# A change to a kernel

A Trainium2 kernel in raw Bass. Each change is traced through the code before it is run; then its result is given, and at the end why.

## The inputs

From the reference program:

~~~python
D_MODEL = 1024
BATCH = 1
SEQ = 512
DEPTH = 2
HEAD_DIM_ATTN = 64
N_HEADS_SB = 8
N_HEADS_DIL = 8
WIDTH_SB = N_HEADS_SB * HEAD_DIM_ATTN
WIDTH_DIL = N_HEADS_DIL * HEAD_DIM_ATTN
ATTN_WIDTH = WIDTH_SB + WIDTH_DIL
DIL_CONFIGS = ((128, 1), (512, 4), (2048, 16))
Q_BLOCK = 128
NUM_BUCKETS = 32
MAX_DISTANCE = 2048
N_HEADS_MLSTM = 8
HEAD_DIM_MLSTM = D_MODEL // N_HEADS_MLSTM
MLSTM_WIDTH = N_HEADS_MLSTM * HEAD_DIM_MLSTM
MLSTM_CHUNK = 128
CONV_WIDTH = 4
FORGET_BIAS_LO = 3.0
FORGET_BIAS_HI = 6.0
D_FF = 2816
N_EVEN = (DEPTH + 1) // 2
N_ODD = DEPTH // 2
EPS = 1e-6
RMS_EPS = 1e-6
LN_EPS = 1e-5
MIX_WIDTH = D_MODEL
POOL_WIDTH = MIX_WIDTH // 2
POOL_WINDOWS = (2, 4, 8, 16)
POOL_GROUPS = len(POOL_WINDOWS)
POOL_GROUP_DIM = POOL_WIDTH // POOL_GROUPS
SSM_WIDTH = MIX_WIDTH - POOL_WIDTH
SSM_GROUP_DIM = 16
SSM_GROUPS = SSM_WIDTH // SSM_GROUP_DIM
SSM_STATE = 64
DT_MIN = 0.001
DT_MAX = 0.1
CONV_CHANNELS = D_MODEL
CONV_KERNEL = 31
N_EVEN_2 = (DEPTH + 1) // 2
def setup_inputs(seed=0):
    out = dict(first_inputs(seed))
    for name, value in second_inputs(seed + 1).items():
        if name != "x":
            out[name + "_2"] = value
    return out
def setup_inputs(seed=0):
    import zlib
    import numpy as np
    out = dict(_drawn_inputs(seed))
    spreads = {}
    factors = {'mlstm_head_g': 21.919,
     'even_norm_2': 3.741,
     'pool_scale_2': 7.115,
     'ssm_log_dt_2': 41.688,
     'ssm_a_re_2': 64.0,
     'ssm_a_im_2': 37.752,
     'ssm_b_re_2': 55.376,
     'ssm_b_im_2': 50.432,
     'ssm_c_re_2': 54.648,
     'ssm_c_im_2': 51.72,
     'odd_norm_2': 4.361,
     'conv_b_2': 22.722,
     'conv_ln_g_2': 18.569,
     'conv_ln_b_2': 51.012}
    for name, (base, spread) in spreads.items():
        noise = np.random.default_rng([zlib.crc32(name.encode()), seed]).standard_normal(out[name].shape)
        drawn = base * np.exp(spread * noise) if base else spread * noise
        out[name] = jnp.asarray(drawn.astype(out[name].dtype))
    for name, factor in factors.items():
        out[name] = (out[name] * factor).astype(out[name].dtype)
    return out
~~~

## The kernel

This version passes the check below. Parts that the changes do not touch are left out, as marked.

~~~python
from contextlib import ExitStack
import numpy as np
import concourse.bass as bass
from concourse import mybir
F32 = mybir.dt.float32
F32R = mybir.dt.float32r
ALU = mybir.AluOpType
ACT = mybir.ActivationFunctionType
AX = mybir.AxisListType
P = 128
T = 512
D = 1024
KD = D // P
FF = 2816
KF = FF // P
DN = (8, 8, 6)
NB_BUCKETS = 32
RING = 4
SLOT = KD * P
HEADS = 8
EPS_RMS = 1e-6
EPS_LN = 1e-5
CONV_K = 31
PAD = CONV_K - 1
MCONV_K = 4
NSTATE_T = 16
TWO_PI = 6.2831845
ROUND = 12582912.0
NEG = -1e30
STRIP_W = 5 * P
OFF = (0, 512, 896, 1152)
PACKED = 1280
SECTIONS = []
for _name, _kinds in (("ffn0", "f"), ("attn", "a"), ("ffn1", "f"), ("ffn2", "f"), ("mlstm", "m"),
                      ("ffn3", "f"), ("even", "e"), ("odd", "o")):
    SECTIONS += {
        "f": [(_name + ".gu", 2 * KF), (_name + ".dn", len(DN) * KD)],
        "a": [("attn.qk", 16), ("attn.v", 8), ("attn.out", 8)],
        "m": [("mlstm.qk", 16), ("mlstm.v", 8), ("mlstm.o", 8), ("mlstm.out", 8)],
        "e": [("even.in", 16), ("even.glu", 4), ("even.out", 8)],
        "o": [("odd.in", 24), ("odd.out", 8)],
    }[_kinds]
BLK, TILE = {}, {}
_b = _t = 0
for _name, _n in SECTIONS:
    BLK[_name], TILE[_name] = _b, _t
    _b += _n
    _t += KD if _name.endswith(("dn", "glu")) else _n
NBLK = dict(SECTIONS)
BLOCKS = _b
SPLIT = {}
# ... lines 52 to 56 left out
TNO = {}
# ... lines 58 to 61 left out
NORMS = ["ffn0.pre", "ffn0.post", "attn.pre", "attn.post", "ffn1.pre", "ffn1.post", "ffn2.pre", "ffn2.post",
         "mlstm.pre", "mlstm.post", "ffn3.pre", "ffn3.post", "even.pre", "odd.pre", "odd.ln", "final"]
ACC = {n: i for i, n in enumerate(n for n in NORMS if n != "odd.ln")}
ACC_STEPS = KD + 1
PRE = [n for n in NORMS if not n.endswith(("post", "ln"))]
UPD = ["ffn0", "attn", "ffn1", "ffn2", "mlstm", "ffn3", "even", "odd"]
VEC = {}
# ... lines 69 to 72 left out
    VEC[_name] = _c
    _c += _n
NVEC = _c
GCOL = {"ffn0.pre": 0, "ffn0.post": 8, "attn.pre": 16, "attn.post": 24, "ffn1.pre": 32, "ffn1.post": 40,
        "ffn2.pre": 48, "ffn2.post": 56, "mlstm.pre": 64, "mlstm.post": 72, "ffn3.pre": 80, "ffn3.post": 88,
        "even.pre": VEC["even_norm"], "odd.pre": VEC["odd_norm"], "final": VEC["final_norm"]}
C_ID, C_TRI, C_ONE, C_INV = 0, P, 2 * P, 3 * P
NCONST = C_INV + 64
def skewed(scratch):
    w = HEADS * STRIP_W
    return bass.AP(tensor=scratch.tensor, offset=scratch.offset + P - 1,
                   ap=[[w - 1, P], [STRIP_W, HEADS], [1, T]])
def build(nc, x_in, weights, vecs, consts, rel_bias, buckets, w_gates, pool_w, bst, cst, scratch, out):
    ctx = ExitStack()
    with ctx:
        def sem(name):
            return ctx.enter_context(nc.semaphore(name))
        def chunks(ap, n=None):
            return ap.rearrange("p (a n) -> p a n", n=n or T)
        def at(buf, i):
            return buf[:, bass.ds(i, 1), :].rearrange("p a n -> p (a n)")
        base = (nc.sbuf_base + 31) // 32 * 32
        X, XH, XL, HF, MIX = 0, 4096, 8192, 12288, 16384
        RAW = MIX + 24576
        WH, WL = RAW + RING * SLOT, RAW + RING * SLOT + 2 * SLOT
        REST = WL + 2 * SLOT
        def place(name, col, cols, dtype=F32):
            return nc.alloc_sbuf_tensor_at(name + "_sb", [P, cols], dtype, offset=base + 4 * col)
# ... lines 101 to 116 left out
        def sb(name, cols):
            rest[0] += cols
            return place(name, rest[0] - cols, cols)
        cst_sb = sb("consts", NCONST)
        vec = sb("vecs", (NVEC + 7) // 8 * 8)[:, 0:NVEC]
        rstd = sb("rstd", T)
# ... lines 123 to 134 left out
        def region(start, n):
            return mix[:, start:start + n]
# ... lines 137 to 145 left out
        zin = chunks(region(4096, 8 * T))
        cosT = chunks(region(8192, 16 * T))
        sinT = chunks(region(16384, 16 * T))
        gpad = region(0, KD * (T + PAD)).rearrange("p (a n) -> p a n", n=T + PAD)
        cc = chunks(region(4608, KD * T))
        zz = chunks(region(8704, KD * T))
        banks = ctx.enter_context(nc.psum_tensor("banks", [P, 8, T], F32))
        lin = [banks[:, i, :] for i in range(4)]
        ps_n = banks[:, 7, :]
        w_loaded = [sem(f"w_loaded{i}") for i in range(RING)]
        blocks_done = sem("blocks_done")
        tiles_freed = sem("tiles_freed")
        gate_act = sem("gate_act")
        in_loaded = sem("in_loaded")
        squares = sem("squares")
        sumsq_ready = sem("sumsq_ready")
        acc_ready = sem("acc_ready")
        branch_sq = sem("branch_sq")
        gate_scaled = sem("gate_scaled")
        up_scaled = sem("up_scaled")
        g_mul = sem("g_mul")
        std_ready = sem("std_ready")
        rstd_ready = sem("rstd_ready")
        xn_ready = sem("xn_ready")
        scaled = sem("scaled")
        x_ready = sem("x_ready")
        prep = sem("prep")
        prep_act = sem("prep_act")
        prep_pe = sem("prep_pe")
        prep_pool = sem("prep_pool")
        strip_line = sem("strip_line")
        strip_out = sem("strip_out")
        strip_in = sem("strip_in")
        out_done = sem("out_done")
        pool_turn = sem("pool_turn")
        tab = sem("tab")
        w_hi = sem("w_hi")
        w_split = sem("w_split")
        t_ready = sem("t_ready")
        hi_ready = sem("hi_ready")
        h_hi = sem("h_hi")
        h_lo = sem("h_lo")
        a_oh = sem("a_oh")
# ... lines 189 to 254 left out
        o_conv = sem("o_conv")
# ... lines 256 to 259 left out
        o_v = sem("o_v")
# ... lines 261 to 275 left out
        POSTS = ["ffn0", "attn", "ffn1", "ffn2", "mlstm", "ffn3"]
        FREE0 = 4
        def g_of(name, c):
            col = GCOL[name] + c
            return vec[:, col:col + 1]
        def high_part(act, name, s, k=0):
            if isinstance(k, int) and BLK[name] + k + s + 2 >= BLOCKS:
                return
            act.wait_ge(w_loaded[(s + 2) % RING], 16 * (BLK[name] // RING + (s + 2) // RING + 1) + 4 * k)
            act.wait_ge(blocks_done, BLK[name] + s + 1 + k)
            act.activation(wh[:, s % 2, :], raw[:, (s + 2) % RING, :], ACT.Copy).then_inc(w_hi, 1)
        def low_part(pool, name, s, k=0):
            if isinstance(k, int) and BLK[name] + k + s + 2 >= BLOCKS:
                return
            pool.wait_ge(w_hi, BLK[name] + s + 3 + k)
            pool.tensor_tensor(wl[:, s % 2, :], raw[:, (s + 2) % RING, :], wh_f[:, s % 2, :],
                               ALU.subtract).then_inc(w_split, 1)
        def first_parts(eng, low):
            for s in range(2):
                if low:
                    eng.wait_ge(w_hi, s + 1)
                    eng.tensor_tensor(wl[:, s, :], raw[:, s, :], wh_f[:, s, :], ALU.subtract).then_inc(w_split, 1)
                else:
                    eng.wait_ge(w_loaded[s], 16)
                    eng.activation(wh[:, s, :], raw[:, s, :], ACT.Copy).then_inc(w_hi, 1)
        def low_parts(pool, name):
            with pool.Fori(0, NBLK[name] // 4) as i:
                for s in range(4):
                    low_part(pool, name, s, 4 * i)
        def split_high(act, key, n=KD, src=None, order=None):
            for j in range(n):
                c = order[j] if order else j
                act.wait_ge(t_ready, TNO[key] + j + 1)
                act.activation(xh[:, c, :], (hf if src is None else src)[:, c, :], ACT.Copy).then_inc(hi_ready, 1)
        def split_low(pool, key, n=KD, src=None, order=None):
            for j in range(n):
                c = order[j] if order else j
                pool.wait_ge(hi_ready, SPLIT[key] + j + 1)
                pool.tensor_tensor(xl[:, c, :], (hf if src is None else src)[:, c, :], xh_f[:, c, :],
                                   ALU.subtract).then_inc(xn_ready, 1)
        DT, XR, PHI, R_, EM, SER, MASK, E1, SI, S2, CO, NR, NI, KRE, KIM, DEN, TA, TB = range(0, 288, 16)
        NMX, LSUM, RL = 288, 296, 304
        def col(c, n=16):
            return small[:, c:c + n]
# ... lines 320 to 323 left out
        LB = NB_BUCKETS + 1
        def prep_tensor(pe):
            pe.wait_ge(prep, 2)
            for hh in range(HEADS):
                if hh >= 2:
                    pe.wait_ge(prep_act, hh - 1)
                for half in range(2):
                    last = pe.matmul(banks[:, 2 * (hh % 2) + half, 0:320], rb8[0:LB, hh, :],
                                     bk[0:LB, 320 * half:320 * half + 320], start=True, stop=True)
                last.then_inc(prep_pe, 1)
        def prep_scalar(act):
# ... lines 335 to 339 left out
            act.wait_ge(in_loaded, 48)
            act.activation(std[:, 0:1], vec[:, 0:1], ACT.Copy).then_inc(a_w, 1)
            act.activation(std[:, 1:2], vec[:, 0:1], ACT.Copy).then_inc(a_oev, 1)
            act.activation(std[:, 2:3], vec[:, 0:1], ACT.Copy).then_inc(a_oev2, 1)
            act.activation(std[:, 3:4], vec[:, 0:1], ACT.Copy).then_inc(a_tc, 1)
            act.activation(std[:, 4:5], vec[:, 0:1], ACT.Copy).then_inc(m_ebc, 1)
            act.activation(std[:, 5:6], vec[:, 0:1], ACT.Copy).then_inc(m_sqr, 1)
            act.activation(std[:, 6:7], vec[:, 0:1], ACT.Copy).then_inc(s_buc, 1)
            for hh in range(HEADS):
                act.wait_ge(prep_pe, hh + 1)
                act.activation(lines[:, hh, :].rearrange("p (a n) -> p a n", a=2),
                               banks[:, 2 * (hh % 2):2 * (hh % 2) + 2, 0:320], ACT.Copy).then_inc(prep_act, 1)
            act.wait_ge(prep_act, HEADS)
            act.dma_start(scratch, region(0, HEADS * STRIP_W)).then_inc(strip_out, 16)
            act.activation(col(DT), vec[:, VEC["log_dt"]:VEC["log_dt"] + 16], ACT.Exp).then_inc(prep_exp, 1)
            act.wait_ge(strip_out, 16)
            act.wait_ge(prep_x, 1)
            act.activation(col(E1), col(XR), ACT.Exp).then_inc(prep_exp, 1)
            act.activation(col(SI), col(PHI), ACT.Sin, scale=TWO_PI).then_inc(prep_exp, 1)
            act.activation(col(S2), col(PHI), ACT.Sin, scale=TWO_PI / 2).then_inc(prep_exp, 1)
        def prep_vector(dve):
            chain = [0]
            def link(ins):
                chain[0] += 1
                ins.then_inc(prep, 1)
                dve.wait_ge(prep, chain[0])
            link(dve.memset(rb[NB_BUCKETS:LB, :], 1.0))
            dve.wait_ge(strip_line, 64)
            link(dve.tensor_copy(rb8[0:LB, :, :], rb[0:LB, :].unsqueeze(2).to_broadcast([LB, HEADS, P])))
            dve.memset(eps[:, 0:1], EPS_RMS)
            dve.memset(eps[:, 1:2], EPS_LN)
            dve.memset(negones[:, :], -1.0).then_inc(tiles_freed, FREE0)
            dve.memset(rstd[:, 0:1], 0.0).then_inc(a_sadd, 2)
            dve.memset(rstd[:, 1:2], 0.0).then_inc(m_dm, 1)
            dve.memset(rstd[:, 2:3], 0.0).then_inc(m_p, 1)
            dve.memset(rstd[:, 3:4], 0.0).then_inc(m_dn, 1)
            dve.memset(rstd[:, 4:5], 0.0).then_inc(m_hid, 2)
            dve.memset(rstd[:, 5:6], 0.0).then_inc(s_rot, 2)
            dve.memset(rstd[:, 7:8], 0.0).then_inc(a_t, 2)
            dve.memset(rstd[:, 8:9], 0.0).then_inc(conv_act, 2)
            dve.memset(rstd[:, 11:12], 0.0).then_inc(h_lo, 2)
            dve.memset(rstd[:, 9:10], 0.0).then_inc(s_pr, 1)
            dve.memset(rstd[:, 10:11], 0.0).then_inc(s_ym, 1)
            dve.memset(rstd[:, 6:7], 0.0).then_inc(s_ych, 1)
            dve.wait_ge(in_loaded, 48)
            for c in (8, 40, 56, 88):
                dve.tensor_scalar(vec[:, c:c + 8], vec[:, c:c + 8], 0.5, None, ALU.mult).then_inc(halved, 1)
            dve.wait_ge(halved, 4)
            are, aim = (vec[:, VEC[n]:VEC[n] + 16] for n in ("a_re", "a_im"))
            tt = dve.tensor_tensor
            ts = dve.tensor_scalar
            dve.wait_ge(prep_exp, 1)
            link(tt(col(XR), are, col(DT), ALU.mult))
            link(tt(col(TA), aim, col(DT), ALU.mult))
            link(ts(col(TA), col(TA), float(1 / (2 * np.pi)), None, ALU.mult))
            link(ts(col(TB), col(TA), ROUND, ROUND, ALU.add, ALU.subtract))
            tt(col(PHI), col(TA), col(TB), ALU.subtract).then_inc(prep_x, 1)
            dve.wait_ge(prep_x, 1)
            link(ts(col(TA), col(XR), 0.5, -0.5, ALU.min, ALU.max))
            link(dve.memset(col(SER), 1.0))
            for k in range(9, 1, -1):
                link(dve.scalar_tensor_tensor(col(SER), col(SER), 1.0 / k, col(TA), ALU.mult, ALU.mult))
                link(ts(col(SER), col(SER), 1.0, None, ALU.add))
# ... lines 403 to 428 left out
        def evac(eng, name, n, fn):
            with eng.Fori(0, n // 4) as i:
                for m in range(4):
                    high_part(eng, name, m, 4 * i)
                    fn(i, m).then_inc(tiles_freed, 1)
# ... lines 434 to 441 left out
        def zcols(kb):
            return (banks[:, 0, :], banks[:, 1, 0:384], banks[:, 2, 0:256], banks[:, 2, 256:384])[kb]
        def packed(buf, kb):
            return buf[:, OFF[kb]:OFF[kb] + T - P * kb]
        def two(buf):
            return buf[:, 0:T], buf[:, T:PACKED].rearrange("p (a n) -> p a n", a=2)
        def attention_in_scalar(act):
            for c in range(16):
                high_part(act, "attn.qk", c % 4, c - c % 4)
                act.activation(qkT[:, c, :], lin[c % 4], ACT.Copy,
                               scale=0.125 if c // 4 % 2 == 0 else 1.0).then_inc(tiles_freed, 1)
            for half, dst in enumerate((va, vd)):
                for s in range(4):
                    high_part(act, "attn.v", s, 4 * half)
                for t in range(4):
                    act.activation(dst[:, t, :], lin[t], ACT.Copy).then_inc(tiles_freed, 1)
        def attention_in_vector(dve):
            pass
        def attention_pool(pool):
            low_parts(pool, "attn.qk")
            low_parts(pool, "attn.v")
            pool.wait_ge(tiles_freed, FREE0 + TILE["attn.v"] + 8)
            with pool.Fori(0, 4) as i:
                pool.tensor_copy(qp, at(qkT, i))
# ... lines 466 to 469 left out
                pool.tensor_copy(vdp.rearrange("p (a n) -> p a n", a=4),
                                 vd[:, :, bass.ds(P * i, P)]).then_inc(a_staged, 1)
                for e in range(2):
                    for buf, signal, done, base in ((sp_[e], a_spr, a_sp, 1), (wk[e], a_w, a_wm, 2)):
# ... lines 474 to 486 left out
                    def scores(qb):
                        pe.wait_ge(a_sadd, 4 * u + qb + 1)
                        pe.matmul(banks[:, 3 + qb % 2, 0:P * (qb + 1)], qdp[rows, P * qb:P * (qb + 1)],
                                  kdp[rows, 0:P * (qb + 1)], start=True, stop=True).then_inc(a_s, 1)
                    def turn(qb):
                        pe.wait_ge(a_p, 4 * u + qb + 1)
                        pe.wait_ge(a_tc, 4 * u + qb + 1)
                        for kb in range(qb + 1):
                            last = pe.transpose(banks[:, 5, P * kb:P * (kb + 1)],
                                                ssb[qb % 2][:, P * kb:P * (kb + 1)], ident)
                        last.then_inc(a_t, 1)
# ... lines 498 to 544 left out
                    def exps(qb):
                        act.wait_ge(a_mx, 4 * u + qb + 1)
                        n = P * (qb + 1)
                        act.activation(ssb[qb % 2][:, 0:n], ssb[qb % 2][:, 0:n], ACT.Exp,
                                       bias=small[:, NMX + qb:NMX + qb + 1],
                                       accum_out=small[:, LSUM + qb:LSUM + qb + 1]).then_inc(a_exp, 1)
                    def copy_turned(qb):
                        act.wait_ge(a_t, 4 * u + qb + 3)
                        for kb in range(qb + 1):
                            o = OFF[kb] + P * (qb - kb)
                            last = act.activation(pT[e][:, o:o + P], banks[:, 5, P * kb:P * (kb + 1)], ACT.Copy)
                        last.then_inc(a_tc, 1)
# ... lines 557 to 583 left out
                    def add_bias(qb):
                        n = P * (qb + 1)
                        dve.wait_ge(a_s, 4 * u + qb + 1)
                        dve.wait_ge(a_t, 4 * u + qb + 1)
                        dve.tensor_tensor(ssb[qb % 2][:, 0:n], banks[:, 3 + qb % 2, 0:n],
                                          strip[:, bass.ds(u, 1), T - n:T].rearrange("p a n -> p (a n)"),
                                          ALU.add).then_inc(a_sadd, 1)
                        dve.wait_ge(a_sadd, 4 * u + qb + 3)
                        dve.tensor_reduce(small[:, NMX + qb:NMX + qb + 1], ssb[qb % 2][:, 0:n], AX.X, ALU.max,
                                          negate=True).then_inc(a_mx, 1)
                    def normalise(qb):
                        n = P * (qb + 1)
                        dve.wait_ge(a_exp, 4 * u + qb + 1)
                        dve.reciprocal(small[:, RL + qb:RL + qb + 1],
                                       small[:, LSUM + qb:LSUM + qb + 1]).then_inc(a_rl, 1)
                        dve.wait_ge(a_rl, 4 * u + qb + 1)
                        dve.tensor_scalar(ssb[qb % 2][:, 0:n], ssb[qb % 2][:, 0:n],
                                          small[:, RL + qb:RL + qb + 1], None, ALU.mult).then_inc(a_p, 1)
# ... lines 602 to 633 left out
        def gates_tensor(pe):
            pe.wait_ge(strip_line, 64)
            for g in range(2):
                for k in range(KD):
                    last = pe.matmul(banks[0:HEADS, 4 + g, :], wg[:, 2 * HEADS * k + HEADS * g:
                                                                 2 * HEADS * k + HEADS * (g + 1)],
                                     hf[:, k, :], start=(k == 0), stop=(k == KD - 1))
            last.then_inc(g_pe, 1)
# ... lines 642 to 726 left out
            def link(ins):
                chain[0] += 1
                ins.then_inc(g_chain, 1)
                dve.wait_ge(g_chain, chain[0])
# ... lines 731 to 820 left out
        def tables_pool(pool):
            pool.wait_ge(e_bb, 8)
            pool.iota(iota_t, [[1, T]], base=0, channel_multiplier=0,
                      allow_small_or_imprecise_dtypes=True).then_inc(iota_ready, 1)
# ... lines 825 to 838 left out
        def tables_scalar(act, n):
            act.wait_ge(tab, n + 1)
            act.activation(at(sinT, n), at(sinT, n), ACT.Sin, scale=TWO_PI)
            act.activation(at(cosT, n), at(cosT, n), ACT.Sin, scale=TWO_PI).then_inc(tab_act, 1)
# ... lines 843 to 859 left out
        Y_ORDER = (4, 5, 6, 7, 0, 1, 2, 3)
        def even_tensor(pe):
# ... lines 862 to 866 left out
            def drive(c, j):
                n = 4 * c + j
                rows = slice(32 * j, 32 * j + 32)
                if j == 0:
                    pe.wait_ge(s_staged, c + 1)
                pe.wait_ge(s_buc, n + 1)
                for q in range(2):
                    last = pe.matmul(banks[:, 4 + q, :], bts[q][rows, :], ucs[rows, :], start=True, stop=True)
                last.then_inc(s_bu, 1)
            def read_out(c, j):
                n = 4 * c + j
                rows = slice(32 * j, 32 * j + 32)
                if j == 0:
                    pe.wait_ge(s_ych, c + 1)
                pe.wait_ge(s_pr, n + 2)
                for q, k in enumerate((0, 1, 2, 2)):
                    last = pe.matmul(banks[rows, 6, :], cs[k][:, rows], pr[q], start=(q == 0), stop=(q == 3),
                                     skip_group_check=True)
                last.then_inc(s_ym, 1)
# ... lines 886 to 891 left out
            pe.wait_ge(xn_ready, SPLIT["glu"] + 4)
            pe.wait_ge(tiles_freed, FREE0 + TILE["even.glu"])
            for b in range(4):
                pe.wait_ge(w_split, BLK["even.glu"] + b + 1)
                if b >= 2:
                    pe.wait_ge(tiles_freed, FREE0 + TILE["even.glu"] + 2 * b - 2)
                for vg in range(2):
                    for k in range(4):
# ... lines 900 to 908 left out
            pe.wait_ge(xn_ready, SPLIT["even.y"] + 8)
            pe.wait_ge(tiles_freed, FREE0 + TILE["even.out"])
        def even_scalar(act):
            for lo, dst, func in ((0, uin, ACT.Copy), (8, zin, ACT.Silu)):
# ... lines 913 to 918 left out
            for q in range(2):
                act.activation(bt[q], banks[:, 4 + q, :], ACT.Copy).then_inc(e_btc, 1)
            def take(c, j):
                n = 4 * c + j
                act.wait_ge(s_bu, n + 1)
                act.wait_ge(s_rot, n + 1)
                act.activation(br[j % 2], banks[:, 4, :], ACT.Copy)
                act.activation(bi[j % 2], banks[:, 5, :], ACT.Copy).then_inc(s_buc, 1)
            with act.Fori(0, 4) as c:
                take(c, 0)
# ... lines 929 to 932 left out
            for b in range(4):
                high_part(act, "even.glu", b)
                if b >= 2:
                    act.wait_ge(tiles_freed, FREE0 + TILE["even.glu"] + 2 * b - 2)
                act.activation(sig_e[b % 2], lin[2 * (b % 2) + 1], ACT.Sigmoid).then_inc(e_sig, 1)
            split_high(act, "even.y", order=Y_ORDER)
# ... lines 939 to 941 left out
        def residual(dve, name):
            with dve.Fori(0, 2) as i:
                for m in range(4):
                    dve.wait_ge(blocks_done, BLK[name] + 4 * i + m + 1)
                    dve.tensor_tensor(at(x, 4 * i + m), at(x, 4 * i + m), lin[m], ALU.add).then_inc(tiles_freed, 1)
        def even_vector(dve):
            ts, tt, stt = dve.tensor_scalar, dve.tensor_tensor, dve.scalar_tensor_tensor
            dve.wait_ge(e_loaded, 64)
            def v3(ap):
                return ap.rearrange("p (a n) -> p a n", a=NSTATE_T)
            def gain(c):
                return col(c).unsqueeze(2).to_broadcast([P, NSTATE_T, 32])
# ... lines 954 to 960 left out
            for q in range(2):
                ts(c_neg[q], c_raw[q], -1.0, None, ALU.mult).then_inc(e_bb, 1)
            tables_vector(dve)
            dve.wait_ge(tab_act, NSTATE_T)
# ... lines 965 to 1006 left out
            for b in range(4):
                dve.wait_ge(e_sig, b + 1)
                tt(hf[:, 4 + b, :], lin[2 * (b % 2)], sig_e[b % 2], ALU.mult).then_inc(tiles_freed, 2)
                dve.wait_ge(tiles_freed, FREE0 + TILE["even.glu"] + 2 * b + 2)
                tt(hf[:, 4 + b, :], hf[:, 4 + b, :], zin[:, 4 + b, :], ALU.mult).then_inc(t_ready, 1)
            for g in range(4):
# ... lines 1013 to 1017 left out
        def even_pool(pool):
            pool.wait_ge(xn_ready, SPLIT["even"] + 8)
            for dst, src in ((b_raw[0], bst[0]), (b_raw[1], bst[1]), (c_raw[0], cst[0]), (c_raw[1], cst[1])):
                pool.dma_start(dst, src).then_inc(e_loaded, 16)
            tables_pool(pool)
            low_parts(pool, "even.in")
            pool.wait_ge(e_btc, 2)
            tt = pool.tensor_tensor
            with pool.Fori(0, 4) as c:
                pool.tensor_copy(ucs, at(uin, c))
                for dst, src in ((bts[0], bt[0]), (bts[1], bt[1]), (cs[0], c_raw[0]), (cs[1], c_neg[0]),
                                 (cs[2], c_neg[1])):
                    last = pool.tensor_copy(dst, src[:, bass.ds(P * c, P)])
                last.then_inc(s_staged, 1)
                for j in range(4):
                    n = 4 * c + j
                    co, si = at(cosT, n), at(sinT, n)
                    pool.wait_ge(s_y, n + 1)
                    pool.wait_ge(s_ym, n + 1)
                    tt(pr[0], co, yr, ALU.mult)
                    tt(pr[1], si, yi, ALU.mult)
                    tt(pr[2], si, yr, ALU.mult)
                    tt(pr[3], co, yi, ALU.mult).then_inc(s_pr, 1)
                pool.wait_ge(s_ym, 4 * c + 5)
            split_low(pool, "glu", 4, uin)
            low_parts(pool, "even.glu")
            split_low(pool, "even.y", order=Y_ORDER)
            low_parts(pool, "even.out")
        sig_o = chunks(region(12800, KD * T))
        mean = region(16896, T)
        def odd_tensor(pe):
            for c in range(KD):
                pe.wait_ge(o_conv, c + 1)
                last = pe.matmul(banks[:, 6, :], ones, cc[:, c, :], start=(c == 0), stop=(c == KD - 1))
            last.then_inc(o_sum, 1)
            sumsq_of(pe, squares, 64)
            pe.wait_ge(xn_ready, SPLIT["odd.y"] + 8)
            pe.wait_ge(tiles_freed, FREE0 + TILE["odd.out"])
        def odd_scalar(act):
            with act.Fori(0, 4) as i:
                for s in range(2):
                    high_part(act, "odd.in", 2 * s, 4 * i)
                    high_part(act, "odd.in", 2 * s + 1, 4 * i)
                    g = gpad[:, bass.ds(2 * i + s, 1), PAD:PAD + T].rearrange("p a n -> p (a n)")
                    act.activation(g, lin[2 * s], ACT.Copy)
                    act.activation(at(sig_o, 2 * i + s), lin[2 * s + 1], ACT.Sigmoid).then_inc(tiles_freed, 2)
            with act.Fori(0, 2) as i:
                for m in range(4):
                    high_part(act, "odd.in", m, 4 * i + 16)
                    act.activation(at(zz, 4 * i + m), lin[m], ACT.Silu).then_inc(tiles_freed, 1)
            act.wait_ge(sumsq_ready, norm_no["odd.ln"])
            for c in range(KD):
                act.wait_ge(o_cen, c + 2)
                act.activation(sq[:, c, :], cc[:, c, :], ACT.Square).then_inc(squares, 1)
            take_std(act, "odd.ln")
            for c in range(KD):
                act.wait_ge(o_n, c + 1)
                b = VEC["ln_b"] + c
                act.activation(cc[:, c, :], cc[:, c, :], ACT.Silu, bias=vec[:, b:b + 1]).then_inc(o_s, 1)
            split_high(act, "odd.y")
            for s in range(NBLK["odd.out"]):
                high_part(act, "odd.out", s % 4, s - s % 4)
        def odd_vector(dve):
            ts, tt, stt = dve.tensor_scalar, dve.tensor_tensor, dve.scalar_tensor_tensor
            dve.memset(gpad[:, :, 0:PAD], 0.0).then_inc(o_v, 1)
            dve.wait_ge(o_v, 1)
            cw = VEC["conv_w"]
            with dve.Fori(0, 4) as i:
                for s in range(2):
                    dve.wait_ge(tiles_freed, FREE0 + TILE["odd.in"] + 4 * i + 2 * s + 2)
                    g = gpad[:, bass.ds(2 * i + s, 1), :].rearrange("p a n -> p (a n)")
                    c = at(cc, 2 * i + s)
                    tt(g[:, PAD:PAD + T], g[:, PAD:PAD + T], at(sig_o, 2 * i + s), ALU.mult).then_inc(g_mul, 1)
                    dve.wait_ge(g_mul, 2 * i + s + 1)
                    def w(tap):
                        return vec[:, bass.ds(2 * CONV_K * i + (cw + CONV_K * s + tap), 1)]
                    ts(c, g[:, 0:T], w(0), vec[:, bass.ds(2 * i + (VEC["conv_b"] + s), 1)], ALU.mult,
                       ALU.add).then_inc(o_v, 1)
                    for tap in range(1, CONV_K):
                        dve.wait_ge(o_v, (CONV_K - 1) * (2 * i + s) + tap + 1)
                        last = stt(c, g[:, tap:tap + T], w(tap), c, ALU.mult, ALU.add)
                        last.then_inc(o_v if tap < CONV_K - 1 else o_conv, 1)
            dve.wait_ge(o_sum, 1)
            ts(mean, banks[:, 6, :], 1.0 / D, None, ALU.mult).then_inc(o_cen, 1)
            dve.wait_ge(o_cen, 1)
            for c in range(KD):
                tt(cc[:, c, :], cc[:, c, :], mean, ALU.subtract).then_inc(o_cen, 1)
            norm_stats(dve, "odd.ln")
            for c in range(KD):
                b = VEC["ln_g"] + c
                stt(cc[:, c, :], cc[:, c, :], vec[:, b:b + 1], rstd[:, :], ALU.mult, ALU.mult).then_inc(o_n, 1)
            for c in range(KD):
                dve.wait_ge(o_s, c + 1)
                tt(hf[:, c, :], cc[:, c, :], zz[:, c, :], ALU.mult).then_inc(t_ready, 1)
            residual(dve, "odd.out")
        def take_std(act, name):
            n = norm_no[name]
            which = 1 if name == "odd.ln" else 0
            act.wait_ge(sumsq_ready, n + 1)
            act.activation(std[:, :], ps_n, ACT.Sqrt, bias=eps[:, which:which + 1],
                           scale=1.0 / D).then_inc(std_ready, 1)
        def norm_stats(dve, name):
            n = norm_no[name]
            dve.wait_ge(std_ready, n + 1)
            dve.reciprocal(rstd[:, :], std[:, :]).then_inc(rstd_ready, 1)
            dve.wait_ge(rstd_ready, n + 1)
        def acc_start(dve, name):
            dve.memset(acc[:, :], 0.0).then_inc(acc_ready, 1)
        def acc_add(dve, name, chunk, k):
            dve.wait_ge(acc_ready, ACC_STEPS * ACC[name] + 1 + k)
            dve.tensor_tensor(acc[:, :], acc[:, :], chunk, ALU.add).then_inc(acc_ready, 1)
        def sum_acc(pe, name):
            pe.wait_ge(acc_ready, ACC_STEPS * (ACC[name] + 1))
            if norm_no[name] > 0:
                pe.wait_ge(std_ready, norm_no[name])
            pe.matmul(ps_n, ones, acc[:, :], start=True, stop=True).then_inc(sumsq_ready, 1)
        def sumsq_of(pe, signal, base, buf=sq):
            for c in range(KD):
                pe.wait_ge(signal, base + c + 1)
                last = pe.matmul(ps_n, ones, buf[:, c, :], start=(c == 0), stop=(c == KD - 1))
            last.then_inc(sumsq_ready, 1)
        def product3(pe, dst, q, t, in_hi, in_lo, first, last):
            cols = slice(t * P, (t + 1) * P)
            pe.matmul(dst, wh[:, q, cols], in_hi, start=first, stop=False)
            pe.matmul(dst, wl[:, q, cols], in_hi, start=False, stop=False)
            return pe.matmul(dst, wh[:, q, cols], in_lo, start=False, stop=last)
        def block_mm(pe, dst, q, hi, lo, n=KD, k0=0, total=KD):
            for k in range(n):
                last = product3(pe, dst, q, k, hi[:, k0 + k, :], lo[:, k0 + k, :], k0 + k == 0,
                                k0 + k == total - 1)
            last.then_inc(blocks_done, 1)
# ... lines 1149 to 1153 left out
            def load(i, s):
                sp.dma_start(raw[:, s, :], weights[bass.ds(4 * i + s, 1)].rearrange("b p n -> (b p) n")
                             ).then_inc(w_loaded[s], 16)
# ... lines 1157 to 1166 left out
        def _(pe):
            def linear(name, lo=0, hi=None):
                hi = NBLK[name] if hi is None else hi
                with pe.Fori(lo // 4, hi // 4) as i:
                    for s in range(4):
                        pe.wait_ge(w_split, BLK[name] + s + 1 + 4 * i)
                        pe.wait_ge(tiles_freed, FREE0 + TILE[name] + 4 * i + s - 3)
                        block_mm(pe, lin[s], s % 2, xh, xl)
            def token_major(name):
                for half in range(2):
                    pe.wait_ge(tiles_freed, FREE0 + TILE[name] + 4 * half)
                    for b in range(4):
                        pe.wait_ge(w_split, BLK[name] + 4 * half + b + 1)
# ... lines 1180 to 1189 left out
            def ffn(name, idx):
                gu, dn_ = name + ".gu", name + ".dn"
                pe.wait_ge(tiles_freed, FREE0 + TILE[gu])
                pe.wait_ge(w_split, BLK[gu] + 2)
                for k in range(KD):
# ... lines 1195 to 1204 left out
                with pe.Fori(1, KF // 2) as i:
                    for s in range(4):
                        pe.wait_ge(w_split, BLK[gu] + s + 1 + 4 * i)
                        if s % 2 == 0:
                            pe.wait_ge(tiles_freed, FREE0 + TILE[gu] + 4 * i + s - 2)
                        block_mm(pe, lin[s], s % 2, xh, xl)
                pe.wait_ge(tiles_freed, FREE0 + TILE[dn_])
                pe.wait_ge(h_lo, 2 + KF * (idx + 1))
                with pe.Fori(0, 2) as i:
                    for m in range(4):
                        pe.wait_ge(tiles_freed, FREE0 + TILE[dn_] + 4 * i + m - 3)
                        k0 = 0
                        for j, n in enumerate(DN):
# ... lines 1218 to 1225 left out
            pe.wait_ge(xn_ready, SPLIT["attn"] + 8)
            pe.wait_ge(tiles_freed, FREE0 + TILE["attn.qk"])
            linear("attn.qk")
            token_major("attn.v")
            attention_tensor(pe)
            pe.wait_ge(tiles_freed, FREE0 + TILE["attn.out"])
            linear("attn.out")
            sum_acc(pe, "attn.post")
# ... lines 1234 to 1236 left out
            pe.wait_ge(xn_ready, SPLIT["mlstm"] + 8)
            pe.wait_ge(tiles_freed, FREE0 + TILE["mlstm.qk"])
            gates_tensor(pe)
            linear("mlstm.qk")
            token_major("mlstm.v")
            pe.wait_ge(tiles_freed, FREE0 + TILE["mlstm.o"])
            linear("mlstm.o")
            mlstm_tensor(pe)
# ... lines 1245 to 1248 left out
            pe.wait_ge(xn_ready, SPLIT["even"] + 8)
            pe.wait_ge(tiles_freed, FREE0 + TILE["even.in"])
            linear("even.in")
            even_tensor(pe)
            linear("even.out")
            sum_acc(pe, "odd.pre")
            pe.wait_ge(xn_ready, SPLIT["odd"] + 8)
            pe.wait_ge(tiles_freed, FREE0 + TILE["odd.in"])
            linear("odd.in")
            odd_tensor(pe)
# ... lines 1259 to 1261 left out
        def _(act):
            def square_x(u, ffn_name=None):
                for c in range(KD):
                    if u == 0:
                        act.wait_ge(in_loaded, 48)
                    elif u <= 6:
                        act.wait_ge(x_ready, 8 * (u - 1) + c + 1)
                    else:
                        act.wait_ge(tiles_freed, FREE0 + TILE[("even.out", "odd.out")[u - 7]] + c + 1)
                    if ffn_name:
                        act.activation(xh[:, c, :], x[:, c, :], ACT.Copy,
                                       scale=g_of(ffn_name + ".pre", c)).then_inc(hi_ready, 1)
                    act.activation(hf[:, c, :], x[:, c, :], ACT.Square).then_inc(squares, 1)
            def branch_out(name):
                per = NBLK[name] // KD
                dst = sq if per > 1 else mix_sq
                with act.Fori(0, 2) as i:
                    for m in range(4):
                        for j in range(per):
                            high_part(act, name, per * m + j, 4 * per * i)
                        act.activation(at(dst, 4 * i + m), lin[m], ACT.Square).then_inc(branch_sq, 1)
                        act.activation(at(hf, 4 * i + m), lin[m], ACT.Copy).then_inc(tiles_freed, 1)
            def ffn(name, idx):
                gu = name + ".gu"
                def silu(i, s):
                    act.wait_ge(gate_scaled, KF * idx + 2 * i + s + 1)
                    act.activation(sg[:, s, :], sg[:, s, :], ACT.Silu).then_inc(gate_act, 1)
                def hidden_high(i, s):
                    act.wait_ge(tiles_freed, FREE0 + TILE[gu] + 4 * i + 2 * s + 2)
                    act.activation(at(hh, 2 * i + s), ht[:, s, :], ACT.Copy).then_inc(h_hi, 1)
                for s in range(2):
                    high_part(act, gu, s)
# ... lines 1294 to 1341 left out
        def _(dve):
            def sum_squares(name):
                u = pre_no[name]
                acc_start(dve, name)
                for c in range(KD):
                    dve.wait_ge(squares, 8 * u + (8 if name == "final" else 0) + c + 1)
                    acc_add(dve, name, hf[:, c, :], c)
                norm_stats(dve, name)
            def branch_squares(name):
                buf = sq if name.startswith("ffn") else mix_sq
                acc_start(dve, name + ".post")
                base = 8 * POSTS.index(name)
                with dve.Fori(0, 2) as i:
                    for m in range(4):
                        dve.wait_ge(branch_sq, base + 4 * i + m + 1)
                        acc_add(dve, name + ".post", at(buf, 4 * i + m), 4 * i + m)
            def pre(name):
                sum_squares(name)
                for c in range(KD):
                    dve.scalar_tensor_tensor(hf[:, c, :], x[:, c, :], g_of(name, c), rstd[:, :],
                                             ALU.mult, ALU.mult).then_inc(t_ready, 1)
            LAG = 3
            def low_x(dve, name, c):
                dve.wait_ge(hi_ready, SPLIT[name] + c + 1)
                dve.scalar_tensor_tensor(xl[:, c, :], x[:, c, :], g_of(name + ".pre", c), xh_f[:, c, :],
                                         ALU.mult, ALU.subtract).then_inc(xn_ready, 1)
            def post(name, next_ffn=None):
                branch_squares(name)
                norm_stats(dve, name + ".post")
                n = 8 * POSTS.index(name)
                for c in range(KD + LAG):
                    if c < KD:
                        dve.scalar_tensor_tensor(hf[:, c, :], hf[:, c, :], g_of(name + ".post", c), rstd[:, :],
                                                 ALU.mult, ALU.mult).then_inc(scaled, 1)
                    if next_ffn and c >= LAG:
                        low_x(dve, next_ffn, c - LAG)
            def ffn(name, idx, next_ffn=None):
                sum_squares(name + ".pre")
                gu, dn = name + ".gu", name + ".dn"
                with dve.Fori(0, KF // 2) as i:
                    for s in range(2):
                        n = 2 * i + (KF * idx + s)
                        dve.wait_ge(blocks_done, BLK[gu] + 4 * i + 2 * s + 1)
                        dve.wait_ge(tiles_freed, FREE0 + TILE[gu] + 4 * i + 2 * s - 2)
                        dve.tensor_tensor(sg[:, s, :], lin[2 * s], rstd[:, :], ALU.mult).then_inc(gate_scaled, 1)
                        dve.wait_ge(blocks_done, BLK[gu] + 4 * i + 2 * s + 2)
                        dve.wait_ge(h_lo, n + 1)
                        dve.tensor_tensor(ht[:, s, :], lin[2 * s + 1], rstd[:, :], ALU.mult).then_inc(up_scaled, 1)
                        dve.wait_ge(gate_act, n + 1)
                        dve.wait_ge(up_scaled, n + 1)
# ... lines 1392 to 1413 left out
        def _(pool):
            def update(name):
                n = 8 * POSTS.index(name)
                for c in range(KD):
                    pool.wait_ge(scaled, n + c + 1)
                    pool.tensor_tensor(x[:, c, :], x[:, c, :], hf[:, c, :], ALU.add).then_inc(x_ready, 1)
            def ffn(name, idx):
                gu = name + ".gu"
                def hidden_low(i, s):
                    pool.wait_ge(h_hi, KF * idx + 2 * i + s + 1)
                    pool.sem_inc(pool_turn, 1)
                    pool.tensor_tensor(at(hl, 2 * i + s), ht[:, s, :], at(hh_f, 2 * i + s),
                                       ALU.subtract).then_inc(h_lo, 1)
# ... lines 1427 to 1435 left out
                        hidden_low(i, s)
                low_parts(pool, name + ".dn")
                update(name)
            first_parts(pool, True)
            ffn("ffn0", 0)
            pool.wait_ge(blocks_done, BLK["attn.qk"])
            pool.dma_start(strip, skewed(scratch)).then_inc(strip_in, 16)
            split_low(pool, "attn")
            attention_pool(pool)
            low_parts(pool, "attn.out")
            update("attn")
            ffn("ffn1", 1)
            ffn("ffn2", 2)
            split_low(pool, "mlstm")
            mlstm_pool(pool)
            low_parts(pool, "mlstm.out")
            update("mlstm")
            ffn("ffn3", 3)
            split_low(pool, "even")
            even_pool(pool)
            split_low(pool, "odd")
            low_parts(pool, "odd.in")
            split_low(pool, "odd.y")
            for s in range(NBLK["odd.out"]):
                low_part(pool, "odd.out", s % 4, s - s % 4)
def bucket(d):
    if d < 16:
        return d
    return min(16 + int(np.log(d / 16) / np.log(2048 / 16) * 16), NB_BUCKETS - 1)
def bias_columns():
    table = np.zeros((NB_BUCKETS + 1, STRIP_W), np.float32)
    for c in range(STRIP_W):
        d = T - 1 - c
        count = 0 if d < 0 else (d <= 128) + (d % 4 == 0) + (d % 16 == 0)
        if d >= 0:
            table[bucket(d), c] = 1.0
        table[NB_BUCKETS, c] = np.log(count) if count else NEG
    return table
def constants():
    c = np.zeros((P, NCONST), np.float32)
    c[:, C_ID:C_ID + P] = np.eye(P)
    c[:, C_TRI:C_TRI + P] = -np.tril(np.ones((P, P)))
    c[:, C_ONE:C_ONE + P] = 1.0
    for g, w in enumerate((2, 4, 8, 16)):
        c[:, C_INV + 16 * g:C_INV + 16 * (g + 1)] = 1.0 / np.minimum(np.arange(1, 17), w)
    return c
def kernel(**inputs):
# ... lines 1483 to 1485 left out
    def blocks(w):
        k, n = w.shape
        return w.reshape(k // P, P, n // P, P).transpose(2, 1, 0, 3).reshape(n // P, P, k)
    def row_blocks(w):
        return w.reshape(4, 2, P, T).transpose(0, 2, 1, 3).reshape(4, P, 2 * T)
    def pairs(u, v):
        return np.stack([u, v], 1).reshape(-1, *u.shape[1:])
    def ffn(layer, j):
        w8.append(pairs(blocks(a["ffn_w_gate"][layer, j]), blocks(a["ffn_w_up"][layer, j])))
        down = np.zeros((KD, P, len(DN) * SLOT), np.float32)
        down[:, :, 0:FF] = blocks(a["ffn_w_down"][layer, j])
        w8.append(down.reshape(KD, P, len(DN), SLOT).transpose(0, 2, 1, 3).reshape(-1, P, SLOT))
# ... lines 1498 to 1527 left out
    def per_channel(v):
        return v.reshape(-1, P).T
    def per_state(v):
        return np.broadcast_to(v.reshape(32, -1), (32, 64)).reshape(NSTATE_T, P).T
# ... lines 1532 to 1544 left out
    def diagonal(v):
        out = np.zeros((NSTATE_T, 2, 64, 2, 16), np.float32)
        v = v.reshape(NSTATE_T, 2, 64, 16)
        out[:, 0, :, 0] = v[:, 0]
        out[:, 1, :, 1] = v[:, 1]
        return out.reshape(NSTATE_T, P, 32).transpose(1, 0, 2).reshape(P, 512)
# ... lines 1551 to 1560 left out
    args = [nc.dram_tensor(k, v.shape, F32, kind="ExternalInput").ap() for k, v in arrays.items()]
    scratch = nc.dram_tensor("scratch", (P, HEADS * STRIP_W), F32, kind="Internal").ap()
    out = nc.dram_tensor("out", (P, KD, T), F32, kind="ExternalOutput").ap()
# ... lines 1564 to 1567 left out
~~~

## The check

Each version is built for the chip and then run in the instruction-level simulator with its race detector on. The run must end, and the outputs must be finite and agree with the reference within bounds. A version can fail by a data race, a semaphore race, a deadlock, NaN or inf, wrong values, a read of memory that it has not written, or a refusal by the build. The simulator fills memory that was never written with NaN and refuses most reads of bytes that still belong to an earlier tile.

## Change 1, to the kernel above

~~~diff
--- before.py
+++ after.py
@@ -22,6 +22,7 @@
 EPS_LN = 1e-5
 CONV_K = 31
 PAD = CONV_K - 1
+POOL_TAPS = 7
 MCONV_K = 4
 NSTATE_T = 16
 TWO_PI = 6.2831845
@@ -164,6 +165,8 @@
         gate_scaled = sem("gate_scaled")
         up_scaled = sem("up_scaled")
         g_mul = sem("g_mul")
+        tap_prod = sem("tap_prod")
+        tap_sum = sem("tap_sum")
         std_ready = sem("std_ready")
         rstd_ready = sem("rstd_ready")
         xn_ready = sem("xn_ready")
@@ -378,6 +381,7 @@
             dve.memset(rstd[:, 7:8], 0.0).then_inc(a_t, 2)
             dve.memset(rstd[:, 8:9], 0.0).then_inc(conv_act, 2)
             dve.memset(rstd[:, 11:12], 0.0).then_inc(h_lo, 2)
+            dve.memset(rstd[:, 12:13], 0.0).then_inc(tap_sum, 1)
             dve.memset(rstd[:, 9:10], 0.0).then_inc(s_pr, 1)
             dve.memset(rstd[:, 10:11], 0.0).then_inc(s_ym, 1)
             dve.memset(rstd[:, 6:7], 0.0).then_inc(s_ych, 1)
@@ -1045,6 +1049,8 @@
             low_parts(pool, "even.out")
         sig_o = chunks(region(12800, KD * T))
         mean = region(16896, T)
+        tap_acc = sig_o
+        taps = [region(17408 + T * j, T) for j in range(POOL_TAPS)]
         def odd_tensor(pe):
             for c in range(KD):
                 pe.wait_ge(o_conv, c + 1)
@@ -1054,6 +1060,7 @@
             pe.wait_ge(xn_ready, SPLIT["odd.y"] + 8)
             pe.wait_ge(tiles_freed, FREE0 + TILE["odd.out"])
         def odd_scalar(act):
+            act.wait_ge(o_v, 1)
             with act.Fori(0, 4) as i:
                 for s in range(2):
                     high_part(act, "odd.in", 2 * s, 4 * i)
@@ -1061,6 +1068,13 @@
                     g = gpad[:, bass.ds(2 * i + s, 1), PAD:PAD + T].rearrange("p a n -> p (a n)")
                     act.activation(g, lin[2 * s], ACT.Copy)
                     act.activation(at(sig_o, 2 * i + s), lin[2 * s + 1], ACT.Sigmoid).then_inc(tiles_freed, 2)
+                    act.wait_ge(g_mul, 2 * i + s + 1)
+                    act.wait_ge(tap_sum, POOL_TAPS * (2 * i + s) + 1)
+                    for j in range(POOL_TAPS):
+                        tap = CONV_K - POOL_TAPS + j
+                        g = gpad[:, bass.ds(2 * i + s, 1), tap:tap + T].rearrange("p a n -> p (a n)")
+                        w = vec[:, bass.ds(2 * CONV_K * i + (VEC["conv_w"] + CONV_K * s + tap), 1)]
+                        act.activation(taps[j], g, ACT.Copy, scale=w).then_inc(tap_prod, 1)
             with act.Fori(0, 2) as i:
                 for m in range(4):
                     high_part(act, "odd.in", m, 4 * i + 16)
@@ -1083,20 +1097,23 @@
             dve.wait_ge(o_v, 1)
             cw = VEC["conv_w"]
             with dve.Fori(0, 4) as i:
+                own = CONV_K - POOL_TAPS
+                gs = [gpad[:, bass.ds(2 * i + s, 1), :].rearrange("p a n -> p (a n)") for s in range(2)]
+                cs_ = [at(cc, 2 * i + s) for s in range(2)]
+                for tap in range(own):
+                    for s in range(2):
+                        w = vec[:, bass.ds(2 * CONV_K * i + (cw + CONV_K * s + tap), 1)]
+                        if tap == 0:
+                            dve.wait_ge(g_mul, 2 * i + s + 1)
+                            ts(cs_[s], gs[s][:, 0:T], w, vec[:, bass.ds(2 * i + (VEC["conv_b"] + s), 1)],
+                               ALU.mult, ALU.add).then_inc(o_v, 1)
+                        else:
+                            dve.wait_ge(o_v, 2 * own * i + 2 * (tap - 1) + s + 2)
+                            stt(cs_[s], gs[s][:, tap:tap + T], w, cs_[s], ALU.mult, ALU.add).then_inc(o_v, 1)
                 for s in range(2):
-                    dve.wait_ge(tiles_freed, FREE0 + TILE["odd.in"] + 4 * i + 2 * s + 2)
-                    g = gpad[:, bass.ds(2 * i + s, 1), :].rearrange("p a n -> p (a n)")
-                    c = at(cc, 2 * i + s)
-                    tt(g[:, PAD:PAD + T], g[:, PAD:PAD + T], at(sig_o, 2 * i + s), ALU.mult).then_inc(g_mul, 1)
-                    dve.wait_ge(g_mul, 2 * i + s + 1)
-                    def w(tap):
-                        return vec[:, bass.ds(2 * CONV_K * i + (cw + CONV_K * s + tap), 1)]
-                    ts(c, g[:, 0:T], w(0), vec[:, bass.ds(2 * i + (VEC["conv_b"] + s), 1)], ALU.mult,
-                       ALU.add).then_inc(o_v, 1)
-                    for tap in range(1, CONV_K):
-                        dve.wait_ge(o_v, (CONV_K - 1) * (2 * i + s) + tap + 1)
-                        last = stt(c, g[:, tap:tap + T], w(tap), c, ALU.mult, ALU.add)
-                        last.then_inc(o_v if tap < CONV_K - 1 else o_conv, 1)
+                    dve.wait_ge(o_v, 2 * own * i + 2 * (own - 1) + s + 2)
+                    dve.wait_ge(tap_sum, POOL_TAPS * (2 * i + s + 1) + 1)
+                    tt(cs_[s], cs_[s], at(tap_acc, 2 * i + s), ALU.add).then_inc(o_conv, 1)
             dve.wait_ge(o_sum, 1)
             ts(mean, banks[:, 6, :], 1.0 / D, None, ALU.mult).then_inc(o_cen, 1)
             dve.wait_ge(o_cen, 1)
@@ -1454,7 +1471,27 @@
             split_low(pool, "even")
             even_pool(pool)
             split_low(pool, "odd")
-            low_parts(pool, "odd.in")
+            def gated(i, s):
+                pool.wait_ge(tiles_freed, FREE0 + TILE["odd.in"] + 4 * i + 2 * s + 2)
+                pool.sem_inc(pool_turn, 1)
+                g = gpad[:, bass.ds(2 * i + s, 1), PAD:PAD + T].rearrange("p a n -> p (a n)")
+                pool.tensor_tensor(g, g, at(sig_o, 2 * i + s), ALU.mult).then_inc(g_mul, 1)
+            with pool.Fori(0, 4) as i:
+                for s in range(2):
+                    low_part(pool, "odd.in", 2 * s, 4 * i)
+                    low_part(pool, "odd.in", 2 * s + 1, 4 * i)
+                    gated(i, s)
+                    a = at(tap_acc, 2 * i + s)
+                    for j in range(1, POOL_TAPS):
+                        pool.wait_ge(tap_prod, POOL_TAPS * (2 * i + s) + j + 1)
+                        if j > 1:
+                            pool.wait_ge(tap_sum, POOL_TAPS * (2 * i + s) + j)
+                        pool.sem_inc(pool_turn, 1)
+                        pool.tensor_tensor(a, taps[0] if j == 1 else a, taps[j],
+                                           ALU.add).then_inc(tap_sum, 2 if j == POOL_TAPS - 1 else 1)
+            with pool.Fori(4, 6) as i:
+                for s in range(4):
+                    low_part(pool, "odd.in", s, 4 * i)
             split_low(pool, "odd.y")
             for s in range(NBLK["odd.out"]):
                 low_part(pool, "odd.out", s % 4, s - s % 4)
~~~

### Trace

1. The diff, hunk by hunk.
   - `POOL_TAPS = 7`.
   - New semaphores `tap_prod` and `tap_sum`.
   - `prep_vector`: a memset of `rstd[:, 12:13]` adds 1 to `tap_sum`.
   - `tap_acc = sig_o`; `taps` is seven 512-column regions from mix column 17408.
   - `odd_scalar`: a wait on `o_v`, then per tile waits on `g_mul` and `tap_sum` and seven scaled copies from `gpad` into `taps`, each adding 1 to `tap_prod`.
   - `odd_vector`: the gate multiply leaves; taps 0..23 run interleaved over two chunks; a last add of `tap_acc` signals `o_conv`.
   - Pool: `low_parts(pool, "odd.in")` becomes a loop of 4 with `gated` and six adds per tile, then `Fori(4, 6)` for the remaining blocks.

2. Placement. `gpad` is 0..4336 (8 x 542), `cc` 4608..8704, `zz` 8704..12800, `sig_o` 12800..16896, `mean` 16896..17408, `taps` 17408..20992. `mix` has 24576 columns, so all fit without overlap and nothing is newly allocated. The new columns were `sinT` (16384..24576). Could a late reader of `sinT` meet the first tap write? Pool's reads precede its own `gated` and finish under `s_pr`, which PE waits on before `s_ym`. Vector work in even feeds the residual, the odd pre-norm, `xn_ready`, PE and `blocks_done`, which ScalarE waits on in `high_part`. Part of `even_vector` is left out, but this chain covers any work before its end. Closed.

3. Tap coverage. `own = 31 - 7 = 24`, so VectorE takes 0..23. ScalarE takes `tap = 24 + j`, j 0..6, giving 24..30. The widest slice is 30:542, exactly the row width. The weight column is `2*31*i + cw + 31*s + tap`, the removed code's formula. Pool adds `taps[0] + taps[1]`, then 2..6. All 31 taps enter once, and the bias enters at tap 0.

4. `tap_sum`, with n = 2i+s. The initial value is 1. For n=0, ScalarE waits for 1; Pool's j=1 makes 2, j=2 waits 2 and makes 3, and so on; j=6 waits 6 and adds 2, giving 8. For n=1 ScalarE waits 8. For n=3: start 22, j=2 waits 23, end 29. For n=7: start 50, j=6 waits 55, end 57; VectorE waits `7*8+1 = 57`. Could different increments meet a wait? The first Pool increment needs `tap_prod` 2, which needs ScalarE past its wait for 1, which only the memset can satisfy. Pool is the sole incrementer after that, each step in a chain.

5. `tap_prod`. Pool waits 7n+j+1. n=0, j=1 waits 2, both products done since ScalarE is strict FIFO and each product increments on completion; j=6 waits 7. n=7, j=6 waits 56 of 56. A rewrite of `taps[j]` for n+1 waits for 7(n+1)+1, reached only when the last add of n is complete. Both directions close.

6. Is `tap_acc` over `sig_o` safe? ScalarE writes `sig_o[n]` and adds 2 to `tiles_freed`; Pool waits `FREE0 + TILE + 4i + 2s + 2`, which is exactly that pair. `gated` reads it. The j=1 add overwrites it only after `tap_prod`, which follows ScalarE's wait on `g_mul` n+1, set by completion of `gated`. Later sigmoids write other chunks. The j=2..6 adds read `a` after the previous add's count, so no reliance is placed on Pool program order.

7. `gpad` accesses. Columns 0..29 are cleared by VectorE with `o_v` 1; ScalarE waits `o_v` 1 before its loop, so tap 24's read of pad columns 24..29 is ordered. ScalarE's copy to columns 30..541 is issued before the sigmoid whose completion Pool awaits on a FIFO engine. Pool multiplies in place and signals `g_mul`; both readers wait for n+1. Nothing writes that chunk afterwards. VectorE and ScalarE then only read together, in SBUF.

8. `o_v` in the interleaved chain. The memset makes 1; each i adds 48. The write at tap t-1, chunk s, brings the count to 48i + 2(t-1) + s + 2, which is the value waited for. i=0, t=1, s=0: waits 2. i=2, t=12, s=1: 96+22+3 = 121, the matching count. i=3, t=23, s=1: 144+44+3 = 191. The final add waits 48i+46+s+2; for i=3, s=1 this is 193, the total. `o_conv` rises in chunk order 0..7, as `odd_tensor` expects.

9. The removed block took a VectorE wait on `tiles_freed` with it. Does its first write to `cc` lose its order? It now waits `g_mul`, produced by Pool after the same `tiles_freed` wait, so the order is carried on. `zz` is read after `o_s`, which ScalarE signals well after the zz activations.

10. Deadlock. In tile n ScalarE does high parts for blocks 2n+2 and 2n+3, evacuates, then waits `g_mul`. Pool does the same two low parts first, then `gated`, then adds. PE needs blocks 2n, 2n+1 split, done in tile n-1, and a bank freed: block 4 wants 1 tile freed and gets 2. ScalarE's waits for `tap_sum` n depend on Pool's adds of n-1, which need only products already issued. VectorE waiting for `g_mul` of s=1 before tap 1 of s=0 blocks neither Pool nor ScalarE. No cycle. Could the new `o_v` wait form one? The memset precedes all VectorE odd.in work and needs nothing from this loop; `pre` precedes it and needs squares issued earlier on ScalarE.

11. Block counts on Pool. `Fori(0, 4)` with four low parts covers offsets 0..15; `Fori(4, 6)` covers 16..23. ScalarE does 16 in its first loop and `4*i + 16` for i 0..1. Parity s%2 and raw slot (s+2)%4 match on both sides.

12. Operands. Pool's new operands are all fp32 SBUF; no PSUM, in accord with the Trainium skill's PSUM page. ScalarE's `scale=w` is a [P,1] pointer, which the Trainium skill's ScalarE page allows, and `square_x` already pairs Copy with such a scale; here its column is register-held. That form on ScalarE is the one operand not printed elsewhere; VectorE uses the same slice as a scalar. The `rstd[:, 12:13]` memset precedes linked `prep` waits and every later overwrite. `pool_turn` has no printed waiter.

13. Weighing. No fault was found. The riskiest access is Pool's overwrite of `sig_o` as `tap_acc`, closed by `pool.wait_ge(tap_prod, POOL_TAPS * (2 * i + s) + j + 1)` behind ScalarE's `act.wait_ge(g_mul, 2 * i + s + 1)`. Reuse of `taps` closes with the `tap_sum` wait. Summation order changes only rounding. The forecast is a pass, with small doubt about the dynamic scale operand and left-out lines.

Verdict before the run: it passes the check (chance of passing: 88 in 100).

### Result

The version passed the check.

## Why change 1 passed

A near version failed with a data race:

~~~text
RaceCondition: Single-core race (core 0)
READ(mix_sb_54) without proper synchronization with prior op WRITE(mix_sb_54) which is DVE instruction #1182, but this READ is only synchronized with DVE instructions through #1181.
Prior Instruction I-9058 : DVE Memset out=[dt.float32@mix_sb_54_set:[[24576, 128], [542, 8], [1, 30]]] mode=Const constant=0  update:S[o_v]++1
Current Instruction I-6732 : ACT Activation out=[dt.float32@mix_sb_54_set+17408:[[24576, 128], [1, 512]]] in=[dt.float32@mix_sb_54_set:R[Activation_tmp_6722][[24576, 128], [1, 512]], 0, dt.float32@vecs_sb_61_set:R[Activation_tmp_6730][[528, 128], [1, 1]], 0] func=ActivationFunctionType.Copy  update:S[tap_prod]++1
~~~

From that version to this one:

~~~diff
--- before.py
+++ after.py
@@ -1061,4 +1061,5 @@
             pe.wait_ge(tiles_freed, FREE0 + TILE["odd.out"])
         def odd_scalar(act):
+            act.wait_ge(o_v, 1)
             with act.Fori(0, 4) as i:
                 for s in range(2):
~~~

The delicate access is ScalarE's read of the padding. `tap = CONV_K - POOL_TAPS + j` starts at 24, so `gpad[..., tap:tap + T]` takes in columns 24..29, which only VectorE's `dve.memset(gpad[:, :, 0:PAD], 0.0).then_inc(o_v, 1)` fills. The new `act.wait_ge(o_v, 1)` orders it.

Before the change, ScalarE touched only columns from `PAD` on. VectorE did the memset, and then the gate multiply and every tap behind its own `dve.wait_ge(o_v, 1)`. Now `g_mul` comes from Pool, whose `gated` waits on `tiles_freed`, an increment by ScalarE after the evacuation. That chain carries nothing about the memset, so `act.wait_ge(g_mul, ...)` alone covers columns 30..541 only.

The near version lacks just the `o_v` wait. Its message names the pair: DVE Memset I-9058, 30 columns by 8 rows, updating `o_v`, against ACT I-6732, which writes `taps[0]` at 17408 and updates `tap_prod`. ScalarE was synchronized through DVE #1181, one short of #1182. The rule comes from the message and the code: a read on another engine of what a compute instruction wrote needs a wait whose chain includes the producer's own increment, or a later one of the producer's engine, on a compute instruction or at or after a drain.

The other new sharing closes too: `tap_prod` and `tap_sum` guard `taps`, and `g_mul` guards the reuse of `sig_o`.

The trace in hindsight. The forecast was right. Step 7 decided it: it names pad columns 24..29 and the `o_v` wait, the pair in the near message. Recounted: `tap_sum` ends at 1 + 8*7 = 57, `tap_prod` at 56, `o_v` at 1 + 4*48 = 193, and the taps end at 20992. 

Step 13 ranks the `sig_o` overwrite as riskiest; the near run shows the padding read as the one that broke. Step 2 rests in part on left-out lines of `even_vector`, and step 12 on a register-held scale not printed elsewhere on ScalarE. The pass settles both for the build and the simulator; a chip was not run.

To carry over. When part of an engine's work moves to other engines, list the bytes each new reader touches, padding included. Check that its waits reach the writer of every part, since a wait on the engine that updated the interior may say nothing about the one that cleared the edge.
